# A change to a kernel

A Trainium2 kernel in raw Bass. Each change is traced through the code before it is run; then its result is given, and at the end why.

## The inputs

From the reference program:

~~~python
D_MODEL = 1024
BATCH = 1
SEQ = 1024
DEPTH = 1
D_MIX = D_MODEL
A_GROUPS = 8
A_GROUP_DIM = 64
A_WIDTH = A_GROUPS * A_GROUP_DIM
A_CONV = 3
DN_HEADS = 4
DN_HEAD_DIM = 128
DN_WIDTH = DN_HEADS * DN_HEAD_DIM
DN_CONV = 4
CHUNK = 64
D_FF = 2816
FF_CONV = 3
P_IN = 3 * A_WIDTH + 4 * DN_WIDTH + 2 * DN_HEADS
N_MOD = 6
EPS = 1e-6
kernel_name = "hybrid_shortconv_gdn_convffn_adaln"
_drawn_inputs = setup_inputs
def setup_inputs(seed: int = 0) -> dict:
    key = jax.random.key(seed)
    ks = jax.random.split(key, 20)
    f32 = jnp.float32
    def nrm(k, shape, s):
        return jax.random.normal(k, shape, f32) * s
    def gain(k, shape):
        return 1.0 + 0.02 * jax.random.normal(k, shape, f32)
    dt = jnp.exp(jax.random.uniform(ks[10], (DEPTH, DN_HEADS), f32, math.log(1e-3), math.log(1e-1)))
    return {
        'x': nrm(ks[0], (BATCH, SEQ, D_MODEL), 1.0),
        'c': nrm(ks[1], (BATCH, D_MODEL), 1.0),
        'ada_w': nrm(ks[2], (DEPTH, D_MODEL, N_MOD * D_MODEL), 0.5 * D_MODEL ** -0.5),
        'ada_b': nrm(ks[3], (DEPTH, N_MOD * D_MODEL), 0.02),
        'norm1_w': gain(ks[4], (DEPTH, D_MODEL)),
        'w_in': nrm(ks[5], (DEPTH, D_MODEL, P_IN), D_MODEL ** -0.5),
        'conv_a_w': nrm(ks[6], (DEPTH, A_CONV, A_WIDTH), A_CONV ** -0.5),
        'norm_a_w': gain(ks[7], (DEPTH, A_WIDTH)),
        'conv_qkv_w': nrm(ks[8], (DEPTH, DN_CONV, 3 * DN_WIDTH), DN_CONV ** -0.5),
        'a_log': jnp.log(jax.random.uniform(ks[9], (DEPTH, DN_HEADS), f32, 1.0, 16.0)),
        'dt_bias': dt + jnp.log(-jnp.expm1(-dt)),
        'norm_dn_w': gain(ks[11], (DEPTH, DN_HEAD_DIM)),
        'w_out': nrm(ks[12], (DEPTH, D_MIX, D_MODEL), D_MIX ** -0.5),
        'norm2_w': gain(ks[13], (DEPTH, D_MODEL)),
        'w_up': nrm(ks[14], (DEPTH, D_MODEL, 2 * D_FF), D_MODEL ** -0.5),
        'conv_ff_w': nrm(ks[15], (DEPTH, FF_CONV, 2 * D_FF), FF_CONV ** -0.5),
        'w_down': nrm(ks[16], (DEPTH, D_FF, D_MODEL), D_FF ** -0.5),
        'norm_f_w': gain(ks[17], (D_MODEL,)),
    }
def setup_inputs(seed=0):
    import zlib
    import numpy as np
    out = dict(_drawn_inputs(seed))
    spreads = {}
    factors = {'norm1_w': 6.676,
     'norm_a_w': 8.0,
     'a_log': 3.026,
     'norm_dn_w': 8.0,
     'norm2_w': 8.0,
     'norm_f_w': 2.887}
    for name, (base, spread) in spreads.items():
        noise = np.random.default_rng([zlib.crc32(name.encode()), seed]).standard_normal(out[name].shape)
        drawn = base * np.exp(spread * noise) if base else spread * noise
        out[name] = __import__('jax').numpy.asarray(drawn.astype(out[name].dtype))
    for name, factor in factors.items():
        out[name] = (out[name] * factor).astype(out[name].dtype)
    return out
~~~

## The kernel

This version passes the check below. Parts that the changes do not touch are left out, as marked.

~~~python
import math
from contextlib import ExitStack
import concourse.bass as bass
from concourse import mybir
F32 = mybir.dt.float32
F32R = mybir.dt.float32r
ALU = mybir.AluOpType
ACT = mybir.ActivationFunctionType
AX_X = mybir.AxisListType.X
P = 128
KIB = 1024
BANK = 512
def ds(start, n):
    return bass.ds(start, n)
def build_program(nc, x, c, ada_w, ada_b, norm1_w, w_in, conv_a_w, norm_a_w, conv_qkv_w, a_log,
                  dt_bias, norm_dn_w, w_out, norm2_w, w_up, conv_ff_w, w_down, norm_f_w, out):
    L, D = x.shape[1], x.shape[2]
    DFF = w_down.shape[1]
    AW = conv_a_w.shape[2]
    DNW = conv_qkv_w.shape[2] // 3
    NH = a_log.shape[1]
    KT = D // P
    TT = L // P
    AT = AW // P
    FT = DFF // P
    NMOD = ada_b.shape[1] // D
# ... lines 27 to 31 left out
    with ctx:
        base = 16512 + 64
        def sb(name, offset, shape, dt=F32):
            return nc.alloc_sbuf_tensor_at(name, [P] + shape, dt, offset=offset)
        o_h = base
        o_q, o_k, o_v, o_z = (base + (64 + 16 * n) * KIB for n in range(4))
        o_a = base + 128 * KIB
        o_w = base + 144 * KIB
        o_c = base + 200 * KIB
        h = sb("h", o_h, [TT, 2, KT, P], F32R)
        q_t = sb("q_t", o_q, [NH, L])
# ... lines 43 to 53 left out
        ident = small("ident", [P])
        ones = small("ones", [P])
# ... lines 56 to 64 left out
        mod = small("mod", [NMOD * KT])
# ... lines 66 to 68 left out
        eps_col = small("eps_col", [1])
# ... lines 70 to 99 left out
        sq = sb("sq", o_w + 40 * KIB, [L])
        ada_raw = sb("ada_raw", o_w + 44 * KIB, [2, KT, P])
        ada_sum = small("ada_sum", [6, P])
        def dn(name, n, slots=None):
            shape = [NH, P] if slots is None else [slots, NH, P]
            return sb(name, o_w + 2 * n * KIB, shape)
# ... lines 106 to 117 left out
        kd = dn("kd", 18, 2)
        rr = dn("rr", 20)
# ... lines 120 to 132 stand in the diff
        wg_split = sb("wg_split", o_w, [2, KT, P], F32R)
        wu_split = sb("wu_split", o_w + 8 * KIB, [2, KT, P], F32R)
        wd_split = sb("wd_split", o_w + 16 * KIB, [2, 2, D], F32R)
        act_split = sb("act_split", o_q, [2, 2, L], F32R)
        wg_raw = sb("wg_raw", o_w + 32 * KIB, [KT, P])
        wu_raw = sb("wu_raw", o_w + 36 * KIB, [KT, P])
        wd_raw = sb("wd_raw", o_w + 40 * KIB, [D])
        gate2_row = sb("gate2_row", o_w + 44 * KIB, [D])
        cg = sb("cg", o_z, [L])
        cu = sb("cu", o_z + 4 * KIB, [L])
        normf_row = sb("normf_row", o_z + 8 * KIB, [D])
        ps = ctx.enter_context(nc.psum_tensor("ps", [P, 8, BANK], F32))
        def bank(n, count=1, width=None):
            v = ps[:, n:n + count, :].rearrange("p b n -> p (b n)")
            return v if width is None else v.rearrange("p (q n) -> p q n", n=width)
        def sem(name):
            return ctx.enter_context(nc.semaphore(name))
        def sems(name, count):
            return [sem(f"{name}{n}") for n in range(count)]
        class s:
            x_in = sems("x_in", 4)
            w_raw_in = sems("w_raw_in", 3)
            rows_in = sem("rows_in")
            ada_first_in = sems("ada_first_in", 4)
# ... lines 157 to 162 left out
            ada_summed = sem("ada_summed")
            ada_in = sems("ada_in", 2)
# ... lines 165 to 172 stand in the diff
            wd_raw_in = sem("wd_raw_in")
            wg_lo = sem("wg_lo")
# ... lines 175 to 188 left out
            dn_kg = sem("dn_kg")
            dn_o = sem("dn_o")
# ... lines 191 to 201 stand in the diff
            wd_hi = sem("wd_hi")
# ... lines 203 to 209 stand in the diff
            norm_hf = sem("norm_hf")
            gates_in = sem("gates_in")
# ... lines 212 to 221 left out
            conv_step = sem("conv_step")
            silu_done = sem("silu_done")
# ... lines 224 to 234 stand in the diff
            dn_dec = sem("dn_dec")
            dn_kdec = sem("dn_kdec")
# ... lines 237 to 239 left out
            dn_b = sem("dn_b")
            dn_v = sem("dn_v")
# ... lines 242 to 247 stand in the diff
            ostat_ln = sem("ostat_ln")
            ostat_rs = sem("ostat_rs")
            yb_ready = sem("yb_ready")
# ... lines 251 to 266 left out
            mod_step = sem("mod_step")
            ba_rows_ready = sem("ba_rows_ready")
# ... lines 269 to 275 stand in the diff
            dn_kk = sem("dn_kk")
            dn_s = sem("dn_s")
            dn_vn = sem("dn_vn")
            dn_st = sem("dn_st")
            diag_ready = sem("diag_ready")
# ... lines 281 to 287 left out
        x_pairs = x.rearrange("b (t p) d -> p (b t) d", p=P)
# ... lines 289 to 292 left out
        wout_v = w_out.rearrange("o (k p) n -> p (o k) n", p=P)
# ... lines 294 to 299 left out
        SH1, SC1, GT1, SH2, SC2, GT2 = (m * KT for m in range(6))
        N1, N2, NF = 0, TT, 2 * TT
        UNITS = 2 * KT
        TH = TT // 2
        M2, LO2 = UNITS, UNITS // 2
        TURN_BANKS = 5
        BA_BANK = [7, 0]
# ... lines 307 to 314 left out
        NPOS = 7
# ... lines 316 to 318 left out
        T_BANK = [0, 2, 0, 2, 0, 2, 0]
# ... lines 320 to 325 left out
        def x_in(tt):
            return s.x_in[tt // 2]
        def raw_in(slot):
            return s.w_raw_in[slot]
        def nth(pos, j):
            return j * NPOS + pos + 1
        def slot_free(pos, j):
# ... lines 333 to 335 left out
            last = max(p for p in range(NPOS) if W_SLOT[p] == W_SLOT[pos])
            return nth(last, j) - NPOS if pos == AX else j * NPOS
        A_LEVELS = [1]
        B_LEVELS = list(range(2, LEVELS))
        LA, LB = len(A_LEVELS), len(B_LEVELS)
        (A_DIAG, A_SUM, A_DIFF, A_MIN, A_KDIFF, A_MASK, A_LT0, A_LT, A_M0, A_UM, A_ATT, A_KD,
         A_CDEC) = range(1, 14)
        A_STEPS = A_CDEC
        B_STEPS = 3 * LB - 1
# ... lines 345 to 348 left out
            b = 1 << lev
            return ap.rearrange("p h (a t n) -> p t (h a) n", t=2, n=b)
# ... lines 351 to 359 stand in the diff
            def load_x(n):
                sp.dma_start(x_lo4[:, 2 * n:2 * n + 2, :] if n < 2 else x_hi4[:, 2 * n - 4:2 * n - 2, :],
                             x_pairs[:, 2 * n:2 * n + 2, :]).then_inc(x_in(2 * n), 16)
# ... lines 363 to 366 left out
            sp.dma_start(rows_a[C_NA:C_NA + AT, :], rows(norm_a_w)).then_inc(s.rows_in, 16)
            sp.dma_start(rows_a[C_DN:C_DN + 1, :], rows(norm_dn_w)).then_inc(s.rows_in, 16)
            sp.dma_start(rows_a[C_CA:C_CA + 3 * AT, :],
# ... lines 370 to 378 left out
            for n in range(4):
                sp.wait_ge(s.x_in[n], 16)
# ... lines 381 to 386 left out
            def wait(sem, value):
                sp.wait_ge(sem, value)
                if not isinstance(value, int):
                    sp.sem_inc(s.sp_past_wait, 1)
# ... lines 391 to 399 left out
            def load_ada(b, j):
                first = GT1 * P + (j * 8 + b) * P
# ... lines 402 to 408 left out
            def projection_loads(j, last):
                for pos in range(1, NPOS):
# ... lines 411 to 417 left out
            sp.wait_ge(s.norm_lo_odd, UNITS // 2)
            sp.wait_ge(s.ba_mm, UNITS)
# ... lines 420 to 434 stand in the diff
                sp.dma_start(wu_raw[:, :, :], wup_v[:, :, DFF:DFF + P]).then_inc(s.wu_raw_in, 16)
                sp.dma_start(wd_raw[:, :], wdown_v[:, 0, :]).then_inc(s.wd_raw_in, 16)
# ... lines 437 to 443 left out
            with sp.Fori(1, FT) as f:
                mlp_loads(f)
            sp.wait_ge(s.norm_lo, LO2 + TT)
            sp.dma_start(normf_row[:, :], norm_f_w.rearrange("(a n) -> a n", a=1).to_broadcast([P, D])
                         ).then_inc(s.normf_in, 16)
            for tt in range(TT):
                sp.wait_ge(s.y_ready, tt + 1)
                sp.dma_start(out_rows[tt], x2[:, tt, :]).then_inc(s.out_done, 16)
            sp.wait_ge(s.out_done, 16 * TT)
        @block.gpsimd
        def _(pool):
# ... lines 455 to 487 left out
            def split_lo(w, hi, lo, wait, n, done):
                pool.wait_ge(wait, n)
                pool.tensor_tensor(lo, w, hi.bitcast(F32), ALU.subtract).then_inc(done, 1)
# ... lines 491 to 519 left out
            def proj_round(j, last):
                for pos in range(1, NPOS):
# ... lines 522 to 526 left out
            with pool.Fori(0, NH - 1) as j:
                proj_round(j, False)
            proj_round(NH - 1, True)
            def dn_a(n, slot):
                wait_reuse(pool, s.dn_r, n - 1)
                pool.wait_ge(s.dn_egb, n + 1)
                pool.tensor_tensor(kg[:, slot, :, :], kc[:, :, :], egb[:, :, :], ALU.mult).then_inc(s.dn_kg, 1)
                wait_reuse(pool, s.dn_o, n - 1)
                pool.tensor_tensor(qd[:, slot, :, :], q_t[:, :, ds(n * P, P)], egb[:, :, :],
                                   ALU.mult).then_inc(s.dn_qd, 1)
            def ya_lo(k):
                pool.wait_ge(s.ya_hi, k + 1)
                pool.tensor_tensor(h[:, :, 1, ds(k, 1), :].rearrange("p t a n -> p (a t) n"),
# ... lines 540 to 568 stand in the diff
                split_lo(wu_raw[:, :, :], wu_split[:, 0, :, :], wu_split[:, 1, :, :], s.wu_hi, f + 1, s.wu_lo)
            def down_tile(f, slot):
                pool.wait_ge(s.wd_raw_in, 16 * (f + 1))
                pool.wait_ge(s.gate_row_ready, 2)
                pool.tensor_tensor(wd_raw[:, :], wd_raw[:, :], gate2_row[:, :], ALU.mult).then_inc(s.wd_gated, 1)
                split_lo(wd_raw[:, :], wd_split[:, slot, 0, :], wd_split[:, slot, 1, :], s.wd_hi, f + 1, s.wd_lo)
# ... lines 575 to 580 left out
            for tt in range(TT):
                split_lo(hf2[:, tt % 2, :, :], h[:, tt, 0, :, :], h[:, tt, 1, :, :],
# ... lines 583 to 597 left out
        def _(act):
            def wait(sem, value):
                act.wait_ge(sem, value)
                if not isinstance(value, int):
                    act.sem_inc(s.act_past_wait, 1)
            def proj_hi(pos, j, free=None):
                slot = W_SLOT[pos]
                wait(raw_in(slot), 16 * use(pos, j))
                if free is not None:
                    wait(s.tile_mm, free)
                act.activation(w_split[:, slot, 0, :, :], w_raw[:, slot, :, :], ACT.Copy).then_inc(s.w_hi_done, 1)
            wait(s.cols_ready, 1)
            act.activation(c_act[:, :], col_a[:, C_C:C_C + KT], ACT.Silu).then_inc(s.c_act_ready, 1)
            def root(pair):
                wait(s.norm_inv, N1 + 2 * pair + 2)
                act.activation(rstd[:, 2 * pair:2 * pair + 2], var[:, 2 * pair:2 * pair + 2],
                               ACT.Sqrt).then_inc(s.norm_rstd, 2)
            for tt in range(TT):
                wait(x_in(tt), 16)
# ... lines 617 to 624 left out
            for u in range(UNITS):
                wait(s.norm_hf, u + 1)
                act.activation(unit(h, 0, u), hf_unit(u), ACT.Copy).then_inc(s.norm_hi, 1)
# ... lines 628 to 646 left out
            def proj_round(j, last):
# ... lines 648 to 675 left out
                act.activation(sq[:, :], flat(k_t, j), ACT.Square).then_inc(s.sq_ready, 1)
                wait(s.tile_mm, j * NPOS + 6)
# ... lines 678 to 683 left out
                wait(s.tile_mm, j * NPOS + 7)
# ... lines 685 to 690 left out
            def dn_vc(n):
                wait_reuse(act, s.dn_r, n)
                act.activation(vc[:, :, :], v_t[:, :, ds(n * P, P)], ACT.Copy).then_inc(s.dn_vc, 1)
            def dn_step(n, slot, a, b, c):
                if a:
                    wait_reuse(act, s.dn_p_b, LB * (n - 1))
                    act.activation(lt[:, slot, :, :], g[:, ds(n, 1), :].rearrange("p a h -> p (a h)").unsqueeze(2)
                                   .to_broadcast([P, NH, P]), ACT.Copy).then_inc(s.dn_gb, 1)
                    wait_reuse(act, s.dn_kt, n)
                    wait_reuse(act, s.dn_kg, n)
                    act.activation(kc[:, :, :], k_t[:, :, ds(n * P, P)], ACT.Copy).then_inc(s.dn_kc, 1)
                    act.wait_ge(s.dn_cum, n + 1)
                    wait_reuse(act, s.dn_qd, n)
                    wait_reuse(act, s.dn_a, n * A_STEPS)
                    act.activation(egb[:, :, :], bank(0, 1, P), ACT.Exp).then_inc(s.dn_egb, 1)
                if c:
                    act.wait_ge(s.dn_r, n - 1)
                    act.activation(rr[:, :, :], bank(6, 1, P), ACT.Copy).then_inc(s.dn_rr, 1)
                if b:
                    dn_vc(n - 1)
                if a:
                    act.wait_ge(s.dn_a, n * A_STEPS + A_MIN)
                    act.activation(dec[:, :, :], dec[:, :, :], ACT.Exp).then_inc(s.dn_dec, 1)
                    act.wait_ge(s.dn_a, n * A_STEPS + A_KDIFF)
                    act.activation(kdec[:, :], kdec[:, :], ACT.Exp).then_inc(s.dn_kdec, 1)
                if c:
                    act.wait_ge(s.dn_o, n - 1)
                    act.activation(q_t[:, :, ds((n - 2) * P, P)], bank(7, 1, P), ACT.Copy).then_inc(s.dn_o_copied, 1)
                if a:
                    act.wait_ge(s.dn_t1, n + 1)
                    act.activation(tm[:, slot, :, :], bank(0, 1, P), ACT.Copy).then_inc(s.dn_t1_copied, 1)
                if b:
                    act.wait_ge(s.dn_b, (n - 1) * B_STEPS + 3 * (LB - 1))
                    wait_reuse(act, s.dn_v, n - 1)
                    act.activation(um_done[:, :, 0:P // 2], um[:, 1 - slot, :, 0:P // 2],
                                   ACT.Copy).then_inc(s.dn_um_copied, 1)
            def ya_hi(k):
# ... lines 728 to 769 stand in the diff
            wait(s.wu_raw_in, 16)
            act.activation(wu_split[:, 0, :, :], wu_raw[:, :, :], ACT.Copy).then_inc(s.wu_hi, 1)
            wait(s.ya_lo, AT)
            for tt in range(TT + 1):
                if tt < TT:
# ... lines 775 to 777 left out
                    act.activation(xn2[:, tt % 2, :], x2[:, tt, :], ACT.Square,
# ... lines 779 to 781 left out
                if tt >= 1:
                    t = tt - 1
                    wait(s.norm_hf, M2 + t + 1)
                    act.activation(h[:, t, 0, :, :], hf2[:, t % 2, :, :], ACT.Copy).then_inc(s.norm_hi, 1)
            wait(s.gate_mm, 2)
            act.activation(gate2_row[:, :], bank(2, 2), ACT.Copy).then_inc(s.gate_row_ready, 1)
            def mlp_pair(i, first, last):
                for u in range(2):
# ... lines 790 to 793 left out
                    if more:
                        wait(s.wg_raw_in, 16 * (f + 2))
                        act.activation(wg_split[:, 0, :, :], wg_raw[:, :, :], ACT.Copy).then_inc(s.wg_hi, 1)
# ... lines 797 to 801 left out
                    act.activation(wd_split[:, u, 0, :], wd_raw[:, :], ACT.Copy).then_inc(s.wd_hi, 1)
                    wait(s.up_tile_mm, f + 1)
                    tap(cu[:, :], bank(2, 2), col_b, C_FF2 + FT + f, s.ff_tapped)
                    if more:
                        wait(s.wu_raw_in, 16 * (f + 2))
                        act.activation(wu_split[:, 0, :, :], wu_raw[:, :, :], ACT.Copy).then_inc(s.wu_hi, 1)
                    wait(s.act_ready, f + 1)
                    act.activation(act_split[:, u, 0, :], cg[:, :], ACT.Copy).then_inc(s.act_hi, 1)
# ... lines 810 to 814 left out
            for tt in range(TT):
# ... lines 816 to 818 left out
                act.activation(cg[:, :], x2[:, tt, :], ACT.Square, accum_out=ss[:, tt:tt + 1]).then_inc(s.norm_ss, 1)
# ... lines 820 to 822 left out
        def _(dve):
# ... lines 824 to 983 left out
            def dn_step(n, slot, a, b, c):
# ... lines 985 to 1003 left out
                if a:
                    dve.wait_ge(s.dn_dec, n + 1)
                    dve.tensor_tensor(dec[:, :, :], dec[:, :, :], all_heads(causal), ALU.mult).then_inc(s.dn_a, 1)
                if b:
                    level_b(n - 1, 1 - slot, 1, "P")
                if a:
                    after(A_MASK)
                    dve.wait_ge(s.dn_kk, n + 1)
                    dve.tensor_tensor(lt[:, slot, :, :], bank(1, 1, P), dec[:, :, :], ALU.mult).then_inc(s.dn_a, 1)
# ... lines 1013 to 1017 left out
                if a:
                    after(A_LT0)
                    dve.tensor_tensor(lt[:, slot, :, :], lt[:, slot, :, :], by_head(chunk_cols(beta, n)),
                                      ALU.mult).then_inc(s.dn_a, 1)
                if b:
                    level_b(n - 1, 1 - slot, 1, "T")
                if a:
                    after(A_LT)
                    dve.tensor_tensor(pm_a[:, :, :], lt[:, slot, :, :],
                                      level_mask[:, 0:1, :].to_broadcast([P, NH, P]), ALU.mult).then_inc(s.dn_a, 1)
# ... lines 1028 to 1030 left out
                    dve.tensor_tensor(um[:, slot, :, :], all_heads(ident), pm_a[:, :, :],
                                      ALU.subtract).then_inc(s.dn_a, 1)
                if b:
                    level_b(n - 1, 1 - slot, 2, "P")
                if a:
                    dve.wait_ge(s.dn_kt, n + 1)
                    wait_reuse(dve, s.dn_o, n - 1)
                    dve.tensor_tensor(att[:, slot, :, :], bank(2, 1, P), dec[:, :, :], ALU.mult).then_inc(s.dn_a, 1)
# ... lines 1039 to 1046 left out
                if a:
                    dve.wait_ge(s.dn_kdec, n + 1)
                    wait_reuse(dve, s.dn_s, n - 1)
                    dve.tensor_tensor(kd[:, slot, :, :], bank(3, 1, P), by_head(kdec[:, :]),
                                      ALU.mult).then_inc(s.dn_a, 1)
                    wait_reuse(dve, s.dn_st, NH * n)
                    dve.tensor_copy(cdec[:, slot, :], egb[:, :, P - 1]).then_inc(s.dn_a, 1)
                for index in range(3, max(LB, 3 + LA)):
                    if b and index < LB:
                        level_b(n - 1, 1 - slot, index, "P")
                    if a and index - 3 < LA:
                        level_a(n, slot, index - 3, "P")
                    if b and index < LB:
# ... lines 1060 to 1066 stand in the diff
            with dve.Fori(0, TT // 2 - 1) as i:
                dn_step(2 * i + 2, 0, True, True, True)
                dn_step(2 * i + 3, 1, True, True, True)
            dn_step(TT, 0, False, True, True)
            dn_step(TT + 1, 1, False, False, True)
# ... lines 1072 to 1086 stand in the diff
                tt, half = n % (2 * TT) // 2, n % 2
                dve.wait_ge(s.out_mm, n + 1)
                if n < 2 * TT:
                    dve.wait_ge(x_in(tt), 32)
                else:
                    dve.wait_ge(s.x2_out, n - 2 * TT + 1)
                piece = x2[:, tt, half * BANK:(half + 1) * BANK]
                dve.tensor_tensor(piece, piece, bank(n % 4 if n < 2 * TT else n % 2), ALU.add).then_inc(s.x2_out, 1)
            def norm2_rows(tt):
                inverse_ms(tt, N2 + tt + 1)
                dve.wait_ge(s.norm_rstd, N2 + tt + 1)
                dve.tensor_scalar(xn2[:, tt % 2, :], x2[:, tt, :], rstd[:, tt:tt + 1], None,
                                  ALU.mult).then_inc(s.norm_xn, 1)
            def norm2_modulate(tt):
                dst = hf2[:, tt % 2, :, :]
# ... lines 1102 to 1104 left out
                dve.tensor_tensor(dst, bank(4 + 2 * (tt % 2), 2, P),
                                  scale2[:, :].unsqueeze(2).to_broadcast([P, KT, P]),
                                  ALU.mult).then_inc(s.norm_step, 1)
# ... lines 1108 to 1115 stand in the diff
                if tt >= 1:
                    norm2_rows(tt - 1)
                if tt >= 2:
                    norm2_modulate(tt - 2)
# ... lines 1120 to 1126 stand in the diff
                conv_tap(dst, src, col_c[:, ds(2 * FT + first_col + f, 1)], 1, step)
                dve.wait_ge(step, f + 1)
                conv_tap(dst, src, col_c[:, ds(first_col + f, 1)], 2, done)
            def drain_down(i):
                for n in range(2 * TT):
                    tt, half = n // 2, n % 2
                    dve.wait_ge(s.down_tile_mm, i * 2 * TT + n + 1)
                    piece = x2[:, tt, half * BANK:(half + 1) * BANK]
# ... lines 1135 to 1164 left out
        def _(pe):
# ... lines 1166 to 1178 left out
            pe.transpose(bank(0)[:, 2 * P:2 * P + NC_ROWS], rows_c[0:NC_ROWS, :],
                         ident[0:NC_ROWS, 0:NC_ROWS]).then_inc(s.rows_turned, 1)
            def turn1(u):
                half, k = u // KT, u % KT
                if k == 0:
                    pe.wait_ge(s.norm_xn, N1 + (half + 1) * TH)
                if u >= TURN_BANKS:
                    pe.wait_ge(s.norm_hf, u - TURN_BANKS + 1)
                for i in range(TH):
                    mm = pe.transpose(bank(2 + u % TURN_BANKS)[:, i * P:(i + 1) * P],
# ... lines 1189 to 1198 left out
            for blk in [4, 5, 6, 7, 0, 1, 2, 3, 8, 9, 10, 11, 12, 13, 14, 15]:
# ... lines 1200 to 1206 left out
                for k in range(KT if n == 1 else 1):
                    mm = pe.matmul(bank(1)[:, blk:blk + 1], ada_first[n][:, k, cols],
# ... lines 1209 to 1217 left out
            for tt in range(TT):
                mm = pe.transpose(bank(BA_BANK[0])[:, tt * 2 * NH:(tt + 1) * 2 * NH],
                                  ba_rows[0:2 * NH, tt * P:(tt + 1) * P], ident[0:2 * NH, 0:2 * NH])
            mm.then_inc(s.ba_turned, 1)
            def turn2(tt):
# ... lines 1223 to 1225 left out
                for k in range(KT):
                    mm = pe.transpose(bank(4 + 2 * (tt % 2), 2, P)[:, k, :],
                                      xn2[:, tt % 2, k * P:(k + 1) * P], ident[:, :])
                mm.then_inc(s.norm_turned, 1)
            def proj_tile(pos, j, free):
                slot = W_SLOT[pos]
                pe.wait_ge(s.w_lo_done, nth(pos, j))
                for half in range(2):
                    pe.wait_ge(*free[half])
                    mm = three_pass(bank(T_BANK[pos] + half),
# ... lines 1236 to 1238 left out
            def statistic(n, weights):
                pe.wait_ge(s.sq_ready, n + 1)
                pe.wait_ge(s.stat_ln, n)
                for half in range(2):
                    mm = pe.matmul(bank(4 + half), weights[:, :], sq[:, half * BANK:(half + 1) * BANK],
                                   start=True, stop=True)
                mm.then_inc(s.stat_mm, 1)
            def ada_columns(j):
                pe.wait_ge(s.ada_summed, 8 * (j + 1))
                pe.wait_ge(s.mod_taken, j)
                for b in range(8):
                    mm = pe.matmul(bank(6)[:, b:b + 1], ada_columns_of(b), ones[:, 0:1], start=True, stop=True)
# ... lines 1251 to 1267 left out
            def heads(dst, a, b, done=None, n=1):
                for hd in range(NH):
                    mm = pe.matmul(dst[:, hd, :], a[:, hd, :], b[:, hd, :], start=True, stop=True)
# ... lines 1271 to 1274 left out
            def level_t(lev, um_, pm, t_bank, done):
# ... lines 1276 to 1278 left out
                dst = bank(t_bank)
# ... lines 1280 to 1283 left out
                for hd in range(NH):
                    mm = pe.matmul(dst[:, 2 * P + hd * half:2 * P + (hd + 1) * half], pm[:, hd, :],
# ... lines 1286 to 1308 left out
            def dn_step(n, slot, a, b, c):
                if a:
                    pe.wait_ge(s.dn_gb, n + 1)
                    wait_reuse(pe, s.dn_t1_copied, n)
                    for hd in range(NH):
                        mm = pe.matmul(bank(0, 1, P)[:, hd, :], lt[:, slot, hd, :], causal[:, :], start=True, stop=True)
# ... lines 1315 to 1317 left out
                if c:
                    pe.wait_ge(s.dn_vc, n - 1)
                    pe.wait_ge(s.dn_kg, n - 1)
                    pe.wait_ge(s.dn_st, NH * (n - 1))
                    for hd in range(NH):
                        pe.matmul(bank(6, 1, P)[:, hd, :], vc[:, hd, :], ident[:, :], start=True, stop=False)
                        mm = pe.matmul(bank(6, 1, P)[:, hd, :], kg[:, slot, hd, :], st[:, hd, :],
                                       start=False, stop=True)
                    mm.then_inc(s.dn_r, 1)
                if b:
                    level_b(n - 1, 1 - slot, 0, "T")
                if a:
                    pe.wait_ge(s.dn_kc, n + 1)
                    wait_reuse(pe, s.dn_al, n * 3 * LA)
# ... lines 1332 to 1334 left out
                if c:
                    pe.wait_ge(s.dn_rr, n - 1)
                    wait_reuse(pe, s.dn_o_copied, n - 2)
                    pe.wait_ge(s.dn_b, (n - 1) * B_STEPS)
                    pe.wait_ge(s.dn_um_copied, n - 1)
                    heads(bank(7, 1, P), um_done, rr, s.dn_v)
                if a:
                    wait_reuse(pe, s.dn_a, n * A_STEPS)
# ... lines 1343 to 1345 left out
                if a:
                    for hd in range(NH):
                        mm = pe.transpose(bank(3, 1, P)[:, hd, :], kc[:, hd, :], ident[:, :])
                    mm.then_inc(s.dn_kt, 1)
                if c:
                    pe.wait_ge(s.dn_vn, n - 1)
                    pe.wait_ge(s.dn_qd, n - 1)
                    for hd in range(NH):
                        pe.matmul(bank(7, 1, P)[:, hd, :], st[:, hd, :], qd[:, slot, hd, :], start=True, stop=False)
                        mm = pe.matmul(bank(7, 1, P)[:, hd, :], vn[:, hd, :], att[:, slot, hd, :],
                                       start=False, stop=True)
                    mm.then_inc(s.dn_o, 1)
                if b:
                    level_b(n - 1, 1 - slot, 2, "P")
                if c:
                    heads(bank(6, 1, P), kd[:, slot, :, :], vn, s.dn_s)
                if b:
                    level_b(n - 1, 1 - slot, 2, "T")
                if a:
                    pe.wait_ge(s.dn_a, n * A_STEPS + A_UM)
                    for hd in range(NH):
                        mm = pe.transpose(bank(0, 1, P)[:, hd, :], um[:, slot, hd, :], ident[:, :])
                    mm.then_inc(s.dn_t1, 1)
                for index in range(3, max(LB, 3 + LA)):
                    if b and index < LB:
                        level_b(n - 1, 1 - slot, index, "P")
                    if a and index - 3 < LA:
                        level_a(n, slot, index - 3, "P")
                    if b and index < LB:
# ... lines 1375 to 1397 stand in the diff
                    if n >= 4:
# ... lines 1399 to 1404 stand in the diff
                dst = bank(n % 4 if group == 0 else n % 2)
                cols = slice(half * BANK, (half + 1) * BANK)
# ... lines 1407 to 1425 stand in the diff
                out_tile(2 * TT + 2 * tt)
                out_tile(2 * TT + 2 * tt + 1)
                if tt >= 2:
# ... lines 1429 to 1435 stand in the diff
                        pe.wait_ge(sem, value)
                    mm = three_pass(bank(first_bank + half),
                                    [(w[:, 0, k, :], w[:, 1, k, :], h_half(0, k, half), h_half(1, k, half))
                                     for k in range(KT)])
                mm.then_inc(mm_done, 1)
            def down(i):
                pe.wait_ge(s.act_lo, 2 * i + 2)
                pe.wait_ge(s.wd_lo, 2 * i + 2)
                for n in range(2 * TT):
# ... lines 1445 to 1452 left out
                    cols = slice(half * BANK, (half + 1) * BANK)
                    mm = three_pass(bank(4 + n % 4),
                                    [(act_split[:, u, 0, toks], act_split[:, u, 1, toks],
                                      wd_split[:, u, 0, cols], wd_split[:, u, 1, cols]) for u in range(2)])
                    mm.then_inc(s.down_tile_mm, 1)
# ... lines 1458 to 1498 left out
~~~

## The check

Each version is built for the chip and then run in the instruction-level simulator with its race detector on. The run must end, and the outputs must be finite and agree with the reference within bounds. A version can fail by a data race, a semaphore race, a deadlock, NaN or inf, wrong values, a read of memory that it has not written, or a refusal by the build. The simulator fills memory that was never written with NaN and refuses most reads of bytes that still belong to an earlier tile. The race detector takes semaphore waits and drains, with what follows from them, as order. Queue order serves between TensorE's matmuls and transposes, except in the row-tile case below; on another engine it does not order a compute instruction's write after an earlier compute instruction's read, whatever the distance. It also counts as data races, when nothing orders them, two engines on one PSUM bank and 32-partition quadrant, reads included; two matmuls from different row tiles of one tiling mode into one bank and quadrant; and two Pool instructions in which different Q7 cores both read or both write the same 16 partitions, the cores being counted from each operand's start partition. A wait on an engine's compute instruction covers its earlier compute instructions. Most reads of SBUF or PSUM bytes last written under another tensor's name are refused, padding included.

## Change 1, to the kernel above

~~~diff
--- before.py
+++ after.py
@@ -120,13 +120,15 @@
         vn = dn("vn", 21)
         st = dn("st", 22)
         vc = dn("vc", 23)
-        osq = sb("osq", o_w + 52 * KIB, [L])
-        wo_split = [sb("wo_split_a", o_w, [4, 2, D], F32R), None]
-        wo_split_q = sb("wo_split_q", o_q, [2, 2, D], F32R)
-        wo_split_z = sb("wo_split_z", o_z, [2, 2, D], F32R)
-        wo_raw = sb("wo_raw", o_w + 32 * KIB, [3, D])
-        gate_row = sb("gate_row", o_w + 44 * KIB, [D])
-        diag = sb("diag", o_w + 48 * KIB, [KT, P])
+        osq = sb("osq", o_w + 32 * KIB, [2, L])
+        h_room = sb("h_room", o_h, [TT, 2, 2, BANK])
+        wo_raw_a = h_room[:, 0:AT, :, 1, :]
+        diag_a = h_room[:, AT, :, 1, :]
+        wo_split = [sb("wo_split_0", o_a, [2, 2, D], F32R), sb("wo_split_2", o_w, [2, 2, D], F32R),
+                    sb("wo_split_4", o_w + 16 * KIB, [2, 2, D], F32R), sb("wo_split_6", o_z, [2, 2, D], F32R)]
+        wo_raw = sb("wo_raw", o_w + 40 * KIB, [2, D])
+        gate_row = sb("gate_row", o_w + 48 * KIB, [D])
+        diag = sb("diag", o_w + 52 * KIB, [KT, P])
         x2 = sb("x2", o_k, [TT, D])
         xn2 = sb("xn2", o_a, [2, D])
         hf2 = sb("hf2", o_a + 8 * KIB, [2, KT, P])
@@ -165,8 +167,11 @@
             norm_lo = sem("norm_lo")
             norm_lo_odd = sem("norm_lo_odd")
             ba_mm = sem("ba_mm")
+            tile_mm = sem("tile_mm")
+            wo_raw_in = sems("wo_raw_in", 2)
+            dn_kc = sem("dn_kc")
+            dn_vc = sem("dn_vc")
             dn_over = sem("dn_over")
-            wo_raw_in = sems("wo_raw_in", 3)
             wo_lo = sem("wo_lo")
             wg_raw_in = sem("wg_raw_in")
             wu_raw_in = sem("wu_raw_in")
@@ -191,11 +196,11 @@
             dn_qd = sem("dn_qd")
             ya_hi = sem("ya_hi")
             ya_lo = sem("ya_lo")
-            gate_row_ready = sem("gate_row_ready")
-            wo_gated = sem("wo_gated")
             wo_hi = sem("wo_hi")
             yb_hi = sem("yb_hi")
             yb_lo = sem("yb_lo")
+            gate_row_ready = sem("gate_row_ready")
+            wo_gated = sem("wo_gated")
             wg_hi = sem("wg_hi")
             wu_hi = sem("wu_hi")
             wd_gated = sem("wd_gated")
@@ -203,7 +208,6 @@
             act_hi = sem("act_hi")
             act_lo = sem("act_lo")
             act_past_wait = sem("act_past_wait")
-            tile_mm = sem("tile_mm")
             norm_inv = sem("norm_inv")
             norm_rstd = sem("norm_rstd")
             norm_ss = sem("norm_ss")
@@ -224,11 +228,9 @@
             ya_norm = sem("ya_norm")
             q_norm = sem("q_norm")
             z_taken = sems("z_taken", 2)
-            dn_vc = sem("dn_vc")
             dn_p_b = sem("dn_p_b")
             dn_gb = sem("dn_gb")
             dn_kt = sem("dn_kt")
-            dn_kc = sem("dn_kc")
             dn_cum = sem("dn_cum")
             dn_a = sem("dn_a")
             dn_rr = sem("dn_rr")
@@ -242,6 +244,7 @@
             dn_um_copied = sem("dn_um_copied")
             gates_ready = sem("gates_ready")
             gate_mm = sem("gate_mm")
+            dn_al = sem("dn_al")
             yb_rs_used = sem("yb_rs_used")
             osq_ready = sem("osq_ready")
             ostat_mm = sem("ostat_mm")
@@ -269,7 +272,6 @@
             ba_turned = sem("ba_turned")
             gate_step = sem("gate_step")
             mod_taken = sem("mod_taken")
-            dn_al = sem("dn_al")
             dn_p_a = sem("dn_p_a")
             dn_t_a = sem("dn_t_a")
             dn_t_b = sem("dn_t_b")
@@ -351,9 +353,11 @@
         def compact(ap, lev):
             return ap.rearrange("p (a n) -> p a n", n=1 << lev)
         def wo_part(k):
-            if k < 4:
-                return wo_split[0][:, k, :, :]
-            return (wo_split_q if k < 6 else wo_split_z)[:, k % 2, :, :]
+            return wo_split[k // 2][:, k % 2, :, :]
+        def wo_raw_of(k):
+            if k < AT:
+                return wo_raw_a[:, k, :, :]
+            return wo_raw[:, k % 2, :].rearrange("p (a n) -> p a n", n=BANK)
         block = ctx.enter_context(nc.Block())
         @block.sync
         def _(sp):
@@ -420,15 +424,18 @@
             with sp.Fori(0, NH - 1) as j:
                 projection_loads(j, False)
             projection_loads(NH - 1, True)
+            sp.wait_ge(s.tile_mm, NH * NPOS)
+            for k in range(AT):
+                sp.dma_start(wo_raw_of(k), wout_v[:, k, :].rearrange("p (a n) -> p a n", n=BANK)
+                             ).then_inc(s.wo_raw_in[k % 2], 16)
+            for tt in range(0, TT, 2):
+                sp.wait_ge(*((s.dn_kc, TT) if tt < TH else (s.dn_vc, TT)))
+                sp.dma_start(x2[:, tt:tt + 2, :], x_pairs[:, tt:tt + 2, :]).then_inc(x_in(tt), 16)
             sp.wait_ge(s.dn_over, 1)
-            for k in range(3):
-                sp.dma_start(wo_raw[:, k, :], wout_v[:, k, :]).then_inc(s.wo_raw_in[k], 16)
-            for tt in range(0, TT, 2):
-                sp.dma_start(x2[:, tt:tt + 2, :], x_pairs[:, tt:tt + 2, :]).then_inc(x_in(tt), 16)
-            for k in range(3, KT):
-                sp.wait_ge(s.wo_lo, k - 2)
-                sp.dma_start(wo_raw[:, k % 3, :], wout_v[:, k, :]).then_inc(
-                    s.wo_raw_in[k % 3], 16)
+            for k in range(AT, KT):
+                sp.wait_ge(s.wo_lo, k - 1)
+                sp.dma_start(wo_raw_of(k), wout_v[:, k, :].rearrange("p (a n) -> p a n", n=BANK)
+                             ).then_inc(s.wo_raw_in[k % 2], 16)
             sp.wait_ge(s.wo_lo, KT)
             for f in range(1):
                 sp.dma_start(wg_raw[:, :, :], wup_v[:, :, 0:P]).then_inc(s.wg_raw_in, 16)
@@ -540,29 +547,32 @@
                                    a_t[:, ds(k, 1), :].rearrange("p a (t n) -> p (a t) n", n=P),
                                    h[:, :, 0, ds(k, 1), :].bitcast(F32).rearrange("p t a n -> p (a t) n"),
                                    ALU.subtract).then_inc(s.ya_lo, 1)
-            dn_a(0, 0)
-            dn_a(1, 1)
-            with pool.Fori(0, TT // 2 - 1) as i:
-                dn_a(2 * i + 2, 0)
-                ya_lo(i)
-                dn_a(2 * i + 3, 1)
-            ya_lo(AT - 1)
-            def wo_tile(k):
-                pool.wait_ge(s.wo_raw_in[k % 3], 16 * (k // 3 + 1))
-                if k == 0:
-                    pool.wait_ge(s.gate_row_ready, 1)
-                pool.tensor_tensor(wo_raw[:, k % 3, :], wo_raw[:, k % 3, :], gate_row[:, :],
-                                   ALU.mult).then_inc(s.wo_gated, 1)
-                split_lo(wo_raw[:, k % 3, :], wo_part(k)[:, 0, :], wo_part(k)[:, 1, :],
-                         s.wo_hi, k + 1, s.wo_lo)
-            for k in range(4):
-                wo_tile(k)
-            for hd in range(NH):
+            def wo_lo(k):
+                split_lo(wo_raw_of(k), wo_part(k)[:, 0, :].rearrange("p (a n) -> p a n", n=BANK),
+                         wo_part(k)[:, 1, :].rearrange("p (a n) -> p a n", n=BANK), s.wo_hi, k + 1, s.wo_lo)
+            def yb_lo(hd):
                 pool.wait_ge(s.yb_hi, hd + 1)
                 pool.tensor_tensor(h[:, :, 1, AT + hd, :], q_t[:, hd, :].rearrange("p (t n) -> p t n", n=P),
                                    h[:, :, 0, AT + hd, :].bitcast(F32), ALU.subtract).then_inc(s.yb_lo, 1)
-            for k in range(4, KT):
-                wo_tile(k)
+            dn_a(0, 0)
+            dn_a(1, 1)
+            ya_lo(0)
+            pool.wait_ge(s.gate_row_ready, 1)
+            for slot in range(2):
+                pool.wait_ge(s.wo_raw_in[slot], 16 * AT // 2)
+            for k in range(AT):
+                pool.tensor_tensor(wo_raw_of(k), wo_raw_of(k), gate_row[:, :].rearrange("p (a n) -> p a n", n=BANK),
+                                   ALU.mult).then_inc(s.wo_gated, 1)
+            with pool.Fori(0, TT // 2 - 1) as i:
+                dn_a(2 * i + 2, 0)
+                ya_lo(i + 1)
+                dn_a(2 * i + 3, 1)
+            for k in range(6):
+                wo_lo(k)
+            for hd in range(NH):
+                yb_lo(hd)
+            wo_lo(6)
+            wo_lo(7)
             def gate_lo(f):
                 split_lo(wg_raw[:, :, :], wg_split[:, 0, :, :], wg_split[:, 1, :, :], s.wg_hi, f + 1, s.wg_lo)
             def up_lo(f):
@@ -728,42 +738,63 @@
                 act.activation(h[:, :, 0, ds(k, 1), :].rearrange("p t a n -> p (a t) n"),
                                a_t[:, ds(k, 1), :].rearrange("p a (t n) -> p (a t) n", n=P),
                                ACT.Copy).then_inc(s.ya_hi, 1)
+            def wo_hi(k):
+                wait(s.wo_gated, k + 1)
+                act.activation(wo_part(k)[:, 0, :].rearrange("p (a n) -> p a n", n=BANK), wo_raw_of(k),
+                               ACT.Copy).then_inc(s.wo_hi, 1)
             wait(s.tile_mm, NH * NPOS)
             wait(s.ada_mm, NH)
             wait(s.w_lo_done, NH * NPOS)
             wait(s.gates_ready, 1)
             wait(s.k_norm, NH)
             dn_step(0, 0, True, False, False)
+            wait(s.gate_mm, 1)
+            act.activation(gate_row[:, :], bank(6, 2), ACT.Copy).then_inc(s.gate_row_ready, 1)
             wait(s.silu_done, 3 * NH)
             dn_step(1, 1, True, True, False)
+            ya_hi(0)
             with act.Fori(0, TT // 2 - 1) as i:
                 dn_step(2 * i + 2, 0, True, True, True)
-                ya_hi(i)
+                ya_hi(i + 1)
                 dn_step(2 * i + 3, 1, True, True, True)
-            ya_hi(AT - 1)
+            wait(s.ya_lo, AT)
+            wo_hi(0)
+            wo_hi(1)
             dn_step(TT, 0, False, True, True)
+            wait(s.dn_a, TT * A_STEPS)
+            wait(s.dn_al, TT * 3 * LA)
+            wait(s.dn_kg, TT)
+            wait(s.dn_qd, TT)
+            wo_hi(2)
             dn_step(TT + 1, 1, False, False, True)
-            def wo_hi_part(k):
-                wait(s.wo_gated, k + 1)
-                act.activation(wo_part(k)[:, 0, :], wo_raw[:, k % 3, :], ACT.Copy).then_inc(s.wo_hi, 1)
-            wait(s.gate_mm, 1)
-            act.activation(gate_row[:, :], bank(2, 2), ACT.Copy).then_inc(s.gate_row_ready, 1)
+            wait(s.dn_b, TT * B_STEPS)
+            wo_hi(3)
             wait(s.dn_o_copied, TT)
-            for hd in range(NH):
-                if hd:
-                    wait(s.yb_rs_used, hd)
-                act.activation(osq[:, :], q_t[:, hd, :], ACT.Square).then_inc(s.osq_ready, 1)
-                wo_hi_part(hd)
-                wait(s.ostat_mm, hd + 1)
-                act.activation(osq[:, :], bank(4, 2), ACT.Ln, bias=eps_col[:, 0:1], scale=1.0 / P).then_inc(s.ostat_ln, 1)
-                wait(s.ostat_ln, hd + 1)
-                act.activation(osq[:, :], osq[:, :], ACT.Exp, scale=-0.5).then_inc(s.ostat_rs, 1)
-                wait(s.yb_ready, hd + 1)
-                act.activation(h[:, :, 0, AT + hd, :], q_t[:, hd, :].rearrange("p (t n) -> p t n", n=P),
-                               ACT.Copy).then_inc(s.yb_hi, 1)
+            wait(s.dn_over, 1)
+            for pair in range(NH // 2):
+                heads = (2 * pair, 2 * pair + 1)
+                for hd in heads:
+                    if pair:
+                        wait(s.yb_rs_used, hd - 1)
+                    act.activation(osq[:, hd % 2, :], q_t[:, hd, :], ACT.Square).then_inc(s.osq_ready, 1)
+                if pair == 0:
+                    wo_hi(4)
+                    wo_hi(5)
+                for hd in heads:
+                    wait(s.ostat_mm, hd + 1)
+                    act.activation(osq[:, hd % 2, :], bank(4 + 2 * (hd % 2), 2), ACT.Ln, bias=eps_col[:, 0:1],
+                                   scale=1.0 / P).then_inc(s.ostat_ln, 1)
+                for hd in heads:
+                    wait(s.ostat_ln, hd + 1)
+                    act.activation(osq[:, hd % 2, :], osq[:, hd % 2, :], ACT.Exp,
+                                   scale=-0.5).then_inc(s.ostat_rs, 1)
+                for hd in heads:
+                    wait(s.yb_ready, hd + 1)
+                    act.activation(h[:, :, 0, AT + hd, :], q_t[:, hd, :].rearrange("p (t n) -> p t n", n=P),
+                                   ACT.Copy).then_inc(s.yb_hi, 1)
             wait(s.yb_lo, NH)
-            for k in range(4, KT):
-                wo_hi_part(k)
+            wo_hi(6)
+            wo_hi(7)
             wait(s.out_a_mm, 1)
             wait(s.wg_raw_in, 16)
             act.activation(wg_split[:, 0, :, :], wg_raw[:, :, :], ACT.Copy).then_inc(s.wg_hi, 1)
@@ -1060,7 +1091,12 @@
                         level_b(n - 1, 1 - slot, index, "T")
                     if a and index - 3 < LA:
                         level_a(n, slot, index - 3, "T")
+            def gate_diag(first_col, dst):
+                for k in range(KT):
+                    dve.tensor_scalar(dst(k), ident[:, :], mod[:, first_col + k:first_col + k + 1], None,
+                                      ALU.mult).then_inc(s.diag_ready, 1)
             dve.wait_ge(s.tile_mm, NH * NPOS)
+            gate_diag(GT1, lambda k: diag_a[:, k // 4, k % 4 * P:(k % 4 + 1) * P])
             dve.memset(st[:, :, :], 0.0).then_inc(s.dn_st, NH)
             dn_step(0, 0, True, False, False)
             dn_step(1, 1, True, True, False)
@@ -1072,15 +1108,14 @@
             dve.wait_ge(s.dn_o_copied, TT)
             dve.wait_ge(s.dn_st, NH * (TT + 1))
             dve.sem_inc(s.dn_over, 1)
-            def gate_diag(first_col):
-                for k in range(KT):
-                    dve.tensor_scalar(diag[:, k, :], ident[:, :], mod[:, first_col + k:first_col + k + 1], None,
-                                      ALU.mult).then_inc(s.diag_ready, 1)
-            gate_diag(GT1)
-            for hd in range(NH):
+            def gate_w_out(k):
+                dve.wait_ge(s.wo_raw_in[k % 2], 16 * (k // 2 + 1))
+                dve.tensor_tensor(wo_raw[:, k % 2, :], wo_raw[:, k % 2, :], gate_row[:, :],
+                                  ALU.mult).then_inc(s.wo_gated, 1)
+            def yb(hd):
                 dve.wait_ge(s.ostat_rs, hd + 1)
                 dve.scalar_tensor_tensor(out=q_t[:, hd, :], in0=q_t[:, hd, :], scalar=neg_dn_w[:, 0:1],
-                                         in1=osq[:, :], op0=ALU.mult, op1=ALU.mult).then_inc(s.yb_rs_used, 1)
+                                         in1=osq[:, hd % 2, :], op0=ALU.mult, op1=ALU.mult).then_inc(s.yb_rs_used, 1)
                 dve.wait_ge(s.yb_rs_used, hd + 1)
                 dve.tensor_tensor(q_t[:, hd, :], q_t[:, hd, :], z_t[:, hd, :], ALU.mult).then_inc(s.yb_ready, 1)
             def drain_out(n):
@@ -1108,8 +1143,12 @@
                 dve.wait_ge(s.norm_step, tt + 1)
                 dve.tensor_tensor(dst, dst, mod[:, SH2:SH2 + KT].unsqueeze(2).to_broadcast([P, KT, P]),
                                   ALU.add).then_inc(s.norm_hf, 1)
+            beside = {1: [(gate_w_out, 4), (gate_w_out, 5), (yb, 0), (yb, 1)], 5: [(yb, 2), (yb, 3)],
+                      7: [(gate_w_out, 6), (gate_w_out, 7)]}
             for n in range(2 * TT):
                 drain_out(n)
+                for what, which in beside.get(n, []):
+                    what(which)
             for tt in range(TT):
                 drain_out(2 * TT + 2 * tt)
                 drain_out(2 * TT + 2 * tt + 1)
@@ -1120,7 +1159,7 @@
             norm2_rows(TT - 1)
             norm2_modulate(TT - 2)
             dve.wait_ge(s.gate_mm, 1)
-            gate_diag(GT2)
+            gate_diag(GT2, lambda k: diag[:, k, :])
             norm2_modulate(TT - 1)
             def conv3(f, dst, src, first_col, tapped, step, done):
                 dve.wait_ge(s.ff_tapped, tapped)
@@ -1375,23 +1414,23 @@
                         level_b(n - 1, 1 - slot, index, "T")
                     if a and index - 3 < LA:
                         level_a(n, slot, index - 3, "T")
+            def gate_row_mm(n, diags, first_bank):
+                pe.wait_ge(s.diag_ready, KT * n)
+                for half in range(2):
+                    mm = pe.matmul(bank(first_bank + half), ones[:, :], diags[half], start=True, stop=True)
+                mm.then_inc(s.gate_mm, 1)
             pe.wait_ge(s.z_taken[1], NH)
             pe.wait_ge(s.conv_step, 11 * NH)
             pe.wait_ge(s.stat_ln, 3 * NH)
             pe.wait_ge(s.mod_taken, NH)
             dn_step(0, 0, True, False, False)
+            gate_row_mm(1, [diag_a[:, half, :] for half in range(2)], 6)
             dn_step(1, 1, True, True, False)
             with pe.Fori(0, TT // 2 - 1) as i:
                 dn_step(2 * i + 2, 0, True, True, True)
                 dn_step(2 * i + 3, 1, True, True, True)
             dn_step(TT, 0, False, True, True)
             dn_step(TT + 1, 1, False, False, True)
-            def gate_row_mm(n):
-                pe.wait_ge(s.diag_ready, KT * n)
-                for half in range(2):
-                    mm = pe.matmul(bank(2 + half), ones[:, :],
-                                   diag[:, half * 4:half * 4 + 4, :], start=True, stop=True)
-                mm.then_inc(s.gate_mm, 1)
             def out_tile(n):
                 group, tt, half = n // (2 * TT), n % (2 * TT) // 2, n % 2
                 if group == 0:
@@ -1399,6 +1438,9 @@
                         pe.wait_ge(s.x2_out, n - 3)
                 else:
                     pe.wait_ge(s.x2_out, n - 1)
+                if n == 0:
+                    pe.wait_ge(s.dn_a, TT * A_STEPS)
+                    pe.wait_ge(s.dn_al, TT * 3 * LA)
                 if n % (2 * TT) == 0:
                     pe.wait_ge(s.wo_lo, 4 * (group + 1))
                     pe.wait_ge(*((s.ya_lo, AT) if group == 0 else (s.yb_lo, NH)))
@@ -1407,19 +1449,19 @@
                 mm = three_pass(dst, [(h[:, tt, 0, k, :], h[:, tt, 1, k, :], wo_part(k)[:, 0, cols],
                                        wo_part(k)[:, 1, cols]) for k in range(4 * group, 4 * group + 4)])
                 mm.then_inc(s.out_mm, 1)
-            gate_row_mm(1)
-            pe.wait_ge(s.gate_row_ready, 1)
             def out_stat(hd):
                 pe.wait_ge(s.osq_ready, hd + 1)
-                pe.wait_ge(s.ostat_ln, hd)
+                if hd >= 2:
+                    pe.wait_ge(s.ostat_ln, hd - 1)
                 for half in range(2):
-                    mm = pe.matmul(bank(4 + half), ones[:, :], osq[:, half * BANK:(half + 1) * BANK],
-                                   start=True, stop=True)
+                    mm = pe.matmul(bank(4 + 2 * (hd % 2) + half), ones[:, :],
+                                   osq[:, hd % 2, half * BANK:(half + 1) * BANK], start=True, stop=True)
                 mm.then_inc(s.ostat_mm, 1)
-            for hd in range(NH):
-                out_stat(hd)
+            stat_after = {0: [0, 1], 6: [2, 3]}
             for n in range(2 * TT):
                 out_tile(n)
+                for hd in stat_after.get(n, []):
+                    out_stat(hd)
             pe.wait_ge(s.out_mm, 2 * TT)
             pe.sem_inc(s.out_a_mm, 1)
             for tt in range(TT):
@@ -1429,7 +1471,7 @@
                     turn2(tt - 2)
             turn2(TT - 2)
             turn2(TT - 1)
-            gate_row_mm(2)
+            gate_row_mm(2, [diag[:, half * 4:half * 4 + 4, :] for half in range(2)], 2)
             def wide_tile(w, first_bank, frees, mm_done, chunks=None):
                 for half in range(2):
                     for sem, value in frees[half]:
~~~

### Trace

1. Hunks in order.
- Buffers: `osq` becomes two slots at o_w+32 KiB. `h_room` aliases `h`, giving `wo_raw_a` and `diag_a`. `wo_split` becomes four pieces at o_a, o_w, o_w+16 KiB, o_z. `wo_raw`, `gate_row` and `diag` move to o_w+40, +48, +52 KiB.
- Semaphores: `wo_raw_in` shrinks from 3 to 2; several declarations move.
- Helpers: `wo_part` is reindexed and `wo_raw_of` is new.
- SP: w_out tiles 0..3 load after `tile_mm`, x2 after `dn_kc`/`dn_vc`, tiles 4..7 after `dn_over`.
- Pool: gates tiles 0..3 early, splits all eight, `ya_lo` shifts by one.
- ACT: early `gate_row` copy from `bank(6, 2)`, `wo_hi` spread out, head statistics in pairs.
- DVE: early `gate_diag`, `gate_w_out`, `yb`, the `beside` table.
- PE: early gate matmul, `out_stat` on banks 4..7 between out tiles.

2. Does `h_room` match `h`? `h` is [8,2,8,128] and `h_room` is [8,2,2,512]; both have 16384 elements. Index 1 of the third dimension is k=4..7. `wo_raw_a` is thus tokens tt=0..3, k 4..7, with 2*512 = 1024 elements per tile; `diag_a` is tt=4, also 1024. The `ya` halves use k 0..3, so their bytes are disjoint. The last projection reads of `h` finish before `sp.wait_ge(s.tile_mm, NH * NPOS)`, and DVE has the same wait before `gate_diag`.

3. Can `yb_hi` overwrite raw tiles still being read? `yb_hi` waits `yb_ready`. DVE issues `yb(0)` after `drain_out(1)`, which waits `out_mm` 2, and `out_tile(0)` waits `wo_lo` 4. Pool's splits of tiles 0..3, and the ACT copies they waited on, are therefore complete. `diag_a` was consumed before `gate_mm`, which ACT waited on. Group 1 reads k 4..7 only after `yb_lo` 4, by which time both halves are written under the name `h`.

4. Is GT1 in `mod` ready for the early `gate_diag`? The load starts at `GT1 * P + (j * 8 + b) * P`, so round j=0 is exactly GT1. `ada_columns(j)` waits `mod_taken` j, so a later round's columns would carry round 0 into `tile_mm` 28. The call sites are left out; nothing printed contradicts that order.

5. Banks 6 and 7 for the gate row. PE waits `mod_taken` NH before `dn_step(0)`, which releases bank 6 from `ada_columns`. ACT reads both banks after `gate_mm` 1. The next printed writer is step 2, `bank(6, 1, P)`, after `pe.wait_ge(s.dn_vc, n - 1)` with value 1. ACT issues `dn_vc(0)` in its step 1, after the gate copy, and a wait on it covers the copy. Bank 7 follows later on PE. The banks of `level_b` are left out.

6. `gate_row` at 48..52 KiB: `vc` is `dn` index 23 and ends at 48, so the recurrence does not reach it. `ada_raw` spans 44..52, and ACT waited `ada_mm` NH. Pool waits `gate_row_ready`. DVE's `gate_w_out` does not, but DVE earlier waits `dn_o_copied` TT, an ACT instruction after the copy, which covers it.

7. Does Pool block the recurrence? It does `dn_a(0)`, `dn_a(1)`, then `ya_lo(0)`, which needs ACT's `ya_hi(0)` after step 1. ACT's step 1 needs only `dn_kg` and `dn_qd` at 1. The gate and tiles 0..3 depend on nothing later. The loop calls `ya_lo` 1,2,3 against `ya_hi` 1,2,3; the last `ya_lo` reaches AT=4 before `wo_hi(0)`. No cycle appears.

8. Counts on `wo_raw_in`: tiles 0 and 2 take slot 0 to 32, tiles 1 and 3 take slot 1 to 32; Pool waits 32 on both, so no partial sum can pass. Tile 4 goes to 48 (`16 * (4 // 2 + 1)`), tile 6 to 64. Tile 4 is issued after `wo_lo` 3, behind Pool's wait; tile 6 after `wo_lo` 5, behind DVE's wait for 48. `wo_gated` gets 4 from Pool, and DVE's fifth follows `out_mm` 2, so its increments are ordered.

9. Early x2 loads: x2 tiles 0..3 cover k_t (16 KiB), tiles 4..7 cover v_t. `dn_kc` 8 follows the last printed k_t read, in ACT's step 7; `dn_vc` 8 the last v_t read. Pool's `kg` and PE's transpose read `kc`. Lines 1332..1334, 1343..1345 and 985..1003 are left out and could name k_t; nothing printed shows that.

10. `wo_split` bytes. Tiles 0,1 cover a_t after `wait(s.ya_lo, AT)`. `wo_hi(2)` plus its low half covers `dn` indices 0..3 while the last chunk still needs `kg`, `qd`, `att`, `kd`. The waits before it are `dn_a` 104, `dn_al`, `dn_kg` 8, `dn_qd` 8, which release producers' inputs such as `kc`, `egb`, `dec`, `pm_a`. Which names sit at 0..3 is in left-out lines. `wo_hi(3)` at indices 4..7 comes after `dn_o` TT and `dn_b`. Tiles 4,5 come after `dn_over`. Tiles 6,7 cover z_t after `yb_lo` 4, which follows all z reads. Later `wd_split` covers tiles 4,5, but `gate_mm` 2 follows every out tile on PE.

11. Pair statistics by hand. ACT squares heads 0 and 1, then `wo_hi(4)` needs `wo_gated` 5. PE does tile 0, stats 0 and 1, tile 1; DVE drains 0 and 1, gates 4 and 5, then waits `ostat_rs` 1. ACT proceeds to Ln and Exp. Heads 2,3: squares wait `yb_rs_used` 1 and 2; PE runs stats 2,3 after tile 6, which needs `x2_out` 3; DVE reaches `yb(2)` after draining 5. Tile 6 is not behind `yb(2)`. At drain 7, tile 6 raw needs `wo_lo` 5, already reachable because Pool's tiles 4,5 precede `yb_lo`. No cycle.

12. PSUM in that phase: `out_tile(0)` waits `dn_a`, `dn_al`, and `wo_lo` 4, the last behind ACT's bank 0 copies. Stats 0 and 1 use banks 4..7; `osq_ready` follows `dn_over`, so level and state readers are finished. Reuse for head 2 waits `ostat_ln` 1, head 3 waits 2. Out tiles stay on banks 0..3.

13. `osq` slots: the square for head 2 waits for DVE's read of slot 0; Ln waits `ostat_mm`, after PE's read. Later `wg_raw` and `wu_raw` over `osq` wait `wo_lo` KT, behind every `yb`. Operands are legal: Pool touches only SBUF, and F32R pieces are written as F32R.

14. Weighing: no printed line yields a failure. The riskiest access is `wo_hi(2)` over the live recurrence region, guarded by `wait(s.dn_a, TT * A_STEPS)` and the three waits after it; the unseen layout is the main doubt, then unseen k_t readers, either of which would give a race. The forecast is a pass.

Verdict before the run: it passes the check (chance of passing: 76 in 100).

### Result

The version passed the check.

## Why change 1 passed

A near version failed with a semaphore race:

~~~text
SemaphoreRace: Pool (I-821) waits for semaphore $125 wo_raw_in0 >= 16, which can be met by SP (I-367) (incremented it to 16) and also by SP (I-369) (incremented it to 32): on hardware the wait may pass after either.
~~~

From that version to this one:

~~~diff
--- before.py
+++ after.py
@@ -559,6 +559,7 @@
             ya_lo(0)
             pool.wait_ge(s.gate_row_ready, 1)
+            for slot in range(2):
+                pool.wait_ge(s.wo_raw_in[slot], 16 * AT // 2)
             for k in range(AT):
-                pool.wait_ge(s.wo_raw_in[k % 2], 16 * (k // 2 + 1))
                 pool.tensor_tensor(wo_raw_of(k), wo_raw_of(k), gate_row[:, :].rearrange("p (a n) -> p a n", n=BANK),
                                    ALU.mult).then_inc(s.wo_gated, 1)
~~~

The easiest place to break was the early load of w_out tiles 0 to 3. SP issues all four under one wait, `sp.wait_ge(s.tile_mm, NH * NPOS)`, on two semaphores, `s.wo_raw_in[k % 2]`. Tiles 0 and 2 therefore share `wo_raw_in0` while both are in flight, and nothing holds the second load until the first has landed or Pool's wait for it has passed.

The near version waited per tile with `16 * (k // 2 + 1)`, so tile 0 waited for 16. The message says that wait can be met by I-367 (incremented it to 16) and also by I-369 (to 32). I-367 and I-369 are likely the loads of tiles 0 and 2. The rule in the message is that a wait which two unordered increments can meet is a semaphore race. The DMA page gives the chip reason: each engine's completion counts separately, so with two DMAs sharing a semaphore the later one's increments can fill the count before the earlier has landed.

This version waits once per slot for `16 * AT // 2`, which is 32, the sum of every increment issued so far. No smaller count is waited on, and 32, being that sum, means both tiles landed. Tiles 4 and up add to the semaphores only after `sp.wait_ge(s.wo_lo, k - 1)`, 3 for tile 4, and Pool's splits follow its wait for 32.

The trace in hindsight. The forecast was right. Step 8 decided it: "Pool waits 32 on both, so no partial sum can pass", which is the very line the near version lacked. Yet step 14 ranked `wo_hi(2)` riskiest and left this wait out of its weighing.

Recounted: AT is 512 / 128 = 4, `16 * AT // 2` is 32, tile 4 goes to 48, tile 6 to 64, and `dn_a` ends at 8 * 13 = 104.

Steps 4, 5, 9 and 10 rested on left-out lines: the call sites of `ada_columns`, the banks of `level_b`, other readers of k_t, and the names at `dn` indices 0 to 3. The pass shows no race there in the simulator. It leaves the chip open.

To carry over. When several DMA loads in flight share one semaphore, check that the consumer waits for the total of all increments issued so far, and that the next load on it is ordered after that wait or after the increments that the wait counts.
